# Four-layer token mixer and gated feed-forward network over 256 tokens

A Trainium2 kernel in raw Bass, and a series of changes to it. Each change is traced through the code, then its result is given.

The kernel runs four layers over a 256 by 1024 activation; each applies one mixer (`fox`, `s5`, `pool`, `fox`) and then a gated feed-forward block, with a normalisation after each. Weight tiles arrive by DMA in the six-slot ring `raw`; the Scalar engine rounds each into `whi`, the Vector engine puts the remainder into `wlo`, and the PE forms three products (hi by hi, hi by lo, lo by hi) in PSUM. The eight PSUM banks are shared by name among all stages, and several SBUF tensors take over the bytes of released ones. Each engine runs its own unrolled program. Counting semaphores such as `w_hi`, `w_lo`, `w_used` and `ylo_sb` order the engines with one another and, where needed, an engine with itself.

## The inputs

The reference program's inputs, by name, type and shape:

~~~text
x: float32 [1, 256, 1024]
ln_g: float32 [4, 2, 1024]
ln_b: float32 [4, 2, 1024]
fox_w_qkv: float32 [2, 1024, 3072]
fox_w_f: float32 [2, 1024, 16]
fox_b_f: float32 [2, 16]
fox_w_o: float32 [2, 1024, 1024]
s5_w_in: float32 [1, 1024, 1024]
s5_a_re: float32 [1, 64, 64]
s5_a_im: float32 [1, 64, 64]
s5_log_dt: float32 [1, 64]
s5_b_re: float32 [1, 64, 64, 16]
s5_b_im: float32 [1, 64, 64, 16]
s5_c_re: float32 [1, 64, 16, 64]
s5_c_im: float32 [1, 64, 16, 64]
s5_d: float32 [1, 1024]
s5_w_glu: float32 [1, 1024, 2048]
s5_b_glu: float32 [1, 2048]
pool_w_in: float32 [1, 1024, 1024]
pool_w_grp: float32 [1, 4, 256, 256]
pool_scale: float32 [1, 1024]
pool_w_out: float32 [1, 1024, 1024]
ffn_w1: float32 [4, 1024, 2816]
ffn_w3: float32 [4, 1024, 2816]
ffn_w2: float32 [4, 2816, 1024]
~~~

## The kernel

This version passes the check below. Parts that the changes do not touch are left out, as marked.

~~~python
from contextlib import ExitStack
import numpy as np
import concourse.bass as bass
from concourse import mybir
F32 = mybir.dt.float32
F32R = mybir.dt.float32r
I32 = mybir.dt.int32
ALU = mybir.AluOpType
ACT = mybir.ActivationFunctionType
AX_X = mybir.AxisListType.X
P = 128
SEQ = 256
D = 1024
KC = D // P
TM = SEQ // P
HALF = 512
DEPTH = 4
D_FF = 2816
FCH = D_FF // P
HEADS, HD = 16, 64
PAIRS = HEADS // 2
GROUPS, GC, ST = 64, 16, 64
STEP = P // GC
NBLK = SEQ // STEP
WINDOWS = (2, 4, 8, 16)
ALPHA = (2.0 * DEPTH) ** 0.25
LN_EPS = 1e-5
NEG = -1.0e30
RAW = 6
SPL = 3
T_FOX = KC + 2 * PAIRS + KC
T_S5 = KC + 2 * KC
T_POOL = KC + 2 + KC
T_FFN = 3 * FCH
MIXERS = ("fox", "s5", "pool", "fox")
MIX_TILES = {"fox": T_FOX, "s5": T_S5, "pool": T_POOL}
C_ID = 0
C_PERM = C_ID + P
C_MASK = C_PERM + P
C_HOT = C_MASK + 2 * P
C_SGN = C_HOT + HEADS
C_NSGN = C_SGN + 1
C_EPS = C_NSGN + 1
C_ID16 = C_EPS + 1
C_INV = C_ID16 + GC
C_N = C_INV + 4 * 16
EXP_C = [1 / 5040, 1 / 720, 1 / 120, 1 / 24, 1 / 6, 0.5]
LN2_HI, LN2_LO = 0.693145751953125, 1.42860677e-06
TWO_PI = (6.28125, 0.0019350051879882812, 3.019916e-07)
MAGIC = 12582912.0
# ... lines 51 to 65 left out
def build(nc, t, layers=DEPTH, last_ffn=True):
    starts = []
    at = 0
    for l in range(layers):
        starts.append(at)
        at += MIX_TILES[MIXERS[l]] + T_FFN
    n_tiles = at
    n_ln = 2 * layers
    with ExitStack() as ctx:
        def sb(name, shape, dt=F32):
            return ctx.enter_context(nc.sbuf_tensor(name, shape, dt))
        def sem(name):
            return ctx.enter_context(nc.semaphore(name))
        bank = [ctx.enter_context(nc.psum_tensor(f"bank{i}", [P, HALF], F32)) for i in range(8)]
        cst = sb("cst", [P, C_N])
        raw = sb("raw", [P, RAW, D])
        whi = sb("whi", [P, SPL, D], F32R)
        wlo = sb("wlo", [P, SPL, D], F32R)
        x_tm = sb("x_tm", [P, TM, D])
        with ExitStack() as inner:
            xhi = inner.enter_context(nc.sbuf_tensor("xhi", [P, KC, SEQ], F32R))
            xlo = inner.enter_context(nc.sbuf_tensor("xlo", [P, KC, SEQ], F32R))
        toepA = sb("toepA", [P, GROUPS // 2, P])
        silu = sb("silu", [P, SEQ])
        hval = sb("hval", [P, SEQ])
        with ExitStack() as inner:
            hhi = inner.enter_context(nc.sbuf_tensor("hhi", [P, 2, SEQ], F32R))
            hlo = inner.enter_context(nc.sbuf_tensor("hlo", [P, 2, SEQ], F32R))
        turn_sb = sb("turn_sb", [P, 2, HALF])
        ln_col = sb("ln_col", [P, 2, 2 * DEPTH, KC])
        stats = sb("stats", [P, TM, 2, 6])
        mv = sb("mv", [P, TM, 2])
        std = sb("std", [P, TM, 1])
        rstd = sb("rstd", [P, TM, 1])
# ... lines 100 to 110 left out
        def overlay(*specs):
            with ExitStack() as inner:
                return [inner.enter_context(nc.sbuf_tensor(n, s, d)) for n, s, d in specs]
        KQ = HD + HEADS
# ... lines 115 to 120 left out
        BT = sb("BT", [P, GROUPS, P])
        CT = sb("CT", [P, GROUPS, STEP, GC])
# ... lines 123 to 125 left out
        def toep_of(g):
            return toepA[:, g, :] if g < GROUPS // 2 else BT[:, g - GROUPS // 4, :]
        res = slot[0][:, :].rearrange("p (m d) -> p m d", m=TM)
        xval = slot[4][:, :].rearrange("p (b c) -> p b c", b=4)
        gb = slot[2][:, :].rearrange("p (k d) -> p k d", k=2)
        raw_landed = [sem(f"raw_landed{i}") for i in range(RAW)]
        w_hi, w_lo, w_used = sem("w_hi"), sem("w_lo"), sem("w_used")
        small_landed = sem("small_landed")
        later_landed, x_landed, bglu_landed = sem("later_landed"), sem("x_landed"), sem("bglu_landed")
        ones_set = sem("ones_set")
        sub_done = sem("sub_done")
        var_ready, std_ready, rstd_ready = sem("var_ready"), sem("std_ready"), sem("rstd_ready")
        xn_ready = [sem("xn0_ready"), sem("xn1_ready")]
        xval_ready = [sem("xval_dve"), sem("xval_act")]
        xnT_ready, xhi_ready, xT_ready = sem("xnT_ready"), sem("xhi_ready"), sem("xT_ready")
        gb_landed, x_ready = sem("gb_landed"), sem("x_ready")
        silu_ready = sem("silu_ready")
        h_ready, hhi_ready, hlo_ready = sem("h_ready"), sem("hhi_ready"), sem("hlo_ready")
        dve_own, act_own, pool_own = sem("dve_own"), sem("act_own"), sem("pool_own")
        stored = sem("stored")
        gate_ps, gate_z, gate_l, ka_rows, qa_rows = sem("gate_ps"), sem("gate_z"), sem("gate_l"), sem("ka_rows"), sem("qa_rows")
        v_sb, q_sb, k_sb = sem("v_sb"), sem("q_sb"), sem("k_sb")
        s_ps, s_sb, e_sb, p_sb = sem("s_ps"), sem("s_sb"), sem("e_sb"), sem("p_sb")
        pT_ps, pT_sb, o_ps, ohi_sb, olo_sb = sem("pT_ps"), sem("pT_sb"), sem("o_ps"), sem("ohi_sb"), sem("olo_sb")
        prm_act, prm_dve = sem("prm_act"), sem("prm_dve")
        lam_ready, zz_ready, bc_scaled, b0_copied, turns = sem("lam_ready"), sem("zz_ready"), sem("bc_scaled"), sem("b0_copied"), sem("turns")
        wb_ps, bt_sb, bt_made, m_ps, m_sb, m_d, m_st, zero_st, tables = (
            sem(n) for n in ("wb_ps", "bt_sb", "bt_made", "m_ps", "m_sb", "m_d", "m_st", "zero_st", "tables"))
        u_ps, ug0_sb, ug1_sb = sem("u_ps"), sem("ug0_sb"), sem("ug1_sb")
# ... lines 155 to 166 left out
        def g3(s, a=0, n=GROUPS, w=NBLK):
            return slot[s][:, a:a + n * w].rearrange("p (g n) -> p g n", g=n)
# ... lines 169 to 177 left out
        BA, BB = (slot[1][:, i * D:(i + 1) * D].rearrange("p (g c) -> p g c", g=GROUPS) for i in range(2))
        CA, CB = (slot[3][:, i * D:(i + 1) * D].rearrange("p (g c) -> p g c", g=GROUPS) for i in range(2))
# ... lines 180 to 184 left out
        PADT = 16
        ub = [slot[1][:, i * 272:(i + 1) * 272] for i in range(6)]
        FIRST = [(cst[:, :], t["consts"]), (ln_col[:, :, :, :], t["ln_col"]), (wf[:, :, :, :], t["wf"]), (bf[:, :], t["bf"]),
                 (prm[:, :, :], t["s5_prm"])]
        LATER = [(dcol[:, :], t["s5_dcol"]), (slot[1][:, :], t["s5_B"]), (slot[3][:, :], t["s5_C"]),
# ... lines 190 to 193 left out
        def _(sp):
            sp.dma_start(x_tm[:, :, :], t["x"].rearrange("(m p) d -> p m d", m=TM)).then_inc(x_landed, 16)
            for dst, src in FIRST:
                sp.dma_start(dst, src).then_inc(small_landed, 16)
            for c in range(RAW):
                sp.dma_start(raw[:, c, :], t["w"][c]).then_inc(raw_landed[c], 16)
            for dst, src in LATER:
                sp.dma_start(dst, src).then_inc(later_landed, 16)
            def toep_load(j):
                dst = toepA[:, 16 * j:16 * j + 16, :] if j < 2 else BT[:, 16 * (j - 1):16 * (j - 1) + 16, :]
                sp.dma_start(dst, t["toep"][:, j * 2 * D:(j + 1) * 2 * D].rearrange("p (g n) -> p g n", g=16)).then_inc(tp_ld[j], 16)
            def u_moves(h):
                sp.wait_ge(u1_sb, h + 1)
                for j in (2 * h, 2 * h + 1):
                    sp.dma_start(U2[32 * j + 16:32 * j + 32, :, :], u_tm[:, 1, 256 * j:256 * j + 256]).then_inc(u2_ld[h], 16)
            def toep_moves(T0):
                sp.wait_ge(m_st, 16 * 64)
                sp.wait_ge(w_used, T0 + KC)
                toep_load(0)
                toep_load(1)
# ... lines 214 to 233 left out
        def _(pool):
# ... lines 235 to 242 left out
            def step(ins):
                own[0] += 1
                ins.then_inc(pool_own, 1)
                pool.wait_ge(pool_own, own[0])
            TT = nc.gpsimd.tensor_tensor
            TS = nc.gpsimd.tensor_scalar
# ... lines 249 to 255 left out
            def s5_parameters():
                G = GROUPS
                def r(i, n=1):
                    return slot[0][:, i * G:(i + n) * G]
# ... lines 260 to 292 left out
                def r(i):
                    return turn_t[:, 0, D // 2 + i * GROUPS:D // 2 + (i + 1) * GROUPS]
# ... lines 295 to 341 left out
        def _(act):
            nxt = [0]
            own = [0]
            def step(ins):
                own[0] += 1
                ins.then_inc(act_own, 1)
                act.wait_ge(act_own, own[0])
            def hi(c):
                act.wait_ge(raw_landed[c % RAW], 16 * (c // RAW + 1))
                if c >= SPL:
                    act.wait_ge(w_used, c - SPL + 1)
                nc.scalar.activation(whi[:, c % SPL, :], raw[:, c % RAW, :], ACT.Copy).then_inc(w_hi, 1)
            def hi_to(c):
                while nxt[0] <= min(c, n_tiles - 1):
                    hi(nxt[0])
                    nxt[0] += 1
            def ln(n, ahead):
# ... lines 359 to 369 left out
                for b in range(4):
                    if b % 2:
                        act.wait_ge(xnT_ready, 4 * (n + 1) + b + 1)
                        for q in range(2):
                            cols = slice(q * SEQ, (q + 1) * SEQ)
                            k = 2 * b + q
                            if n < 0:
                                ins = nc.scalar.copy(xval[:, b, cols], bank[4 + b][:, cols])
                            else:
                                ins = nc.scalar.activation(xval[:, b, cols], bank[4 + b][:, cols], ACT.Identity,
                                                           scale=ln_col[:, 0, n, k:k + 1], bias=ln_col[:, 1, n, k:k + 1])
                        ins.then_inc(xval_ready[1], 1)
                    act.wait_ge(xval_ready[b % 2], 2 * (n + 1) + b // 2 + 1)
                    nc.scalar.activation(xhi[:, 2 * b:2 * b + 2, :], xval[:, b, :].rearrange("p (k t) -> p k t", k=2), ACT.Copy).then_inc(xhi_ready, 1)
            def ffn(l):
                T0 = starts[l] + MIX_TILES[MIXERS[l]]
                E0 = FCH * l
                def chunk(c):
                    t0 = T0 + 3 * c
                    hi(t0 + 2)
                    act.wait_ge(w_used, t0 + (0 if c else 1))
                    nc.scalar.activation(silu[:, :], bank[4][:, 0:SEQ], ACT.Silu).then_inc(silu_ready, 1)
                    hi(t0 + 3)
                    act.wait_ge(h_ready, E0 + c + 1)
                    nc.scalar.activation(hhi[:, c % 2, :], hval[:, :], ACT.Copy).then_inc(hhi_ready, 1)
                    hi(t0 + 4)
                hi_to(T0 + 1)
                nc.scalar.preload_act_table(ACT.Silu)
                def bt_block(b):
                    for i in range(2):
                        act.wait_ge(wb_ps, 2 * b + i + 1)
                        nc.scalar.copy(BT[:, 8 * b + 4 * i:8 * b + 4 * i + 4, :], bank[6 + i][:, :].rearrange("p (g n) -> p g n", g=4)).then_inc(bt_sb, 1)
                def m_half(h):
                    for i in range(2):
                        act.wait_ge(m_ps, 2 * h + i + 1)
                        nc.scalar.copy(Msb[h][:, 4 * i:4 * i + 4, :], bank[6 + i][:, :].rearrange("p (g n) -> p g n", g=4)).then_inc(m_sb, 1)
                s5_here = l == 0 and layers > 1
                for c in range(FCH - 1):
                    chunk(c)
                    if s5_here and c == 1:
                        act.wait_ge(bc_scaled, 1)
                        nc.scalar.copy(BTs[:, :, STEP - 1, :], BA).then_inc(b0_copied, 1)
                    if s5_here and 5 <= c < 13:
                        bt_block(c - 5)
                    if s5_here and c == FCH - 2:
                        m_half(0)
                c = FCH - 1
                hi(T0 + 3 * c + 2)
                act.wait_ge(w_used, T0 + 3 * c)
                nc.scalar.activation(silu[:, :], bank[4][:, 0:SEQ], ACT.Silu).then_inc(silu_ready, 1)
                act.wait_ge(h_ready, E0 + c + 1)
                nc.scalar.activation(hhi[:, c % 2, :], hval[:, :], ACT.Copy).then_inc(hhi_ready, 1)
                if s5_here:
                    m_half(1)
                nxt[0] = T0 + T_FFN
                hi_to(T0 + T_FFN)
            def fox(l, f):
                T0 = starts[l]
                hi_to(T0 + 2)
                act.wait_ge(gate_z, f + 1)
                step(nc.scalar.activation(zg[:, 2, :], zg[:, 1, :], ACT.Exp, scale=-1.0))
                nc.scalar.activation(zg[:, 2, :], zg[:, 2, :], ACT.Ln, bias=1.0).then_inc(gate_l, 1)
# ... lines 432 to 436 left out
                for j in range(2):
                    act.wait_ge(w_used, T0 + KC)
                    nc.scalar.copy(vt[:, 0, j * HALF:(j + 1) * HALF], bank[j][:, :]).then_inc(v_sb, 1)
                E1 = PAIRS * f
                E2 = HEADS * f
                for j in range(PAIRS + 2):
# ... lines 443 to 445 left out
                    if j < PAIRS:
                        act.wait_ge(w_used, tq + 1)
                        for s in range(2):
                            nc.scalar.copy(qa[0:HD, 2 * j + s, :], bank[4][s * HD:(s + 1) * HD, 0:SEQ]).then_inc(q_sb, 1)
                        hi_to(tq + 3)
                    if j >= 2:
                        for s in range(2):
                            act.wait_ge(pT_ps, E2 + 2 * (j - 2) + s + 1)
                            if j >= 3:
                                act.wait_ge(o_ps, E1 + j - 2)
                            nc.scalar.copy(pT[:, s, :], bank[s][:, 0:3 * P]).then_inc(pT_sb, 1)
                    if 1 <= j <= PAIRS:
                        for s in range(2):
# ... lines 459 to 463 left out
                    if j >= 2:
                        act.wait_ge(o_ps, E1 + j - 1)
                        nc.scalar.copy(ohi[:, j - 2, :], bank[2 + j % 2][:, 0:SEQ]).then_inc(ohi_sb, 1)
                for c in range(KC - 1):
                    hi_to(T0 + KC + 2 * PAIRS + c + 2)
            def s5(l):
                T0 = starts[l]
                def u_out(h):
                    act.wait_ge(u_ps, h + 1)
                    nc.scalar.copy(u_tm[:, 0, h * HALF:(h + 1) * HALF], bank[2 * h][:, :]).then_inc(u0_sb, 1)
                    act.wait_ge(u0_sb, h + 1)
                    for j in (2 * h, 2 * h + 1):
                        act.dma_start(U2[32 * j:32 * j + 16, :, :], u_tm[:, 0, 256 * j:256 * j + 256]).then_inc(u2_ld[h], 16)
                def u_grouped(h):
                    act.wait_ge(u2_ld[h], 16 * 4)
                    q = slice(64 * h, 64 * h + 64)
                    nc.scalar.copy(Ugs[q, 0:8, :, :], U2s[q, 0:8, :, :]).then_inc(ug0_sb, 1)
                def u_turned(j):
                    act.wait_ge(uT_ps, j + 1)
                    nc.scalar.copy(Ust[:, 16 * j:16 * j + 16, :], bank[4 + j][:, :].rearrange("p (g n) -> p g n", g=16)).then_inc(uT_sb, 1)
                def states(j):
                    act.wait_ge(st_ps, j + 1)
                    nc.scalar.copy(Ssb[:, 16 * j:16 * j + 16, :], bank[j][:, :].rearrange("p (g n) -> p g n", g=16)).then_inc(st_sb, 1)
                ys = ys2.rearrange("p s (g c) -> p g s c", g=16)
                def gelu(b):
                    act.wait_ge(y_ps, b + 1)
                    nc.scalar.activation(ys[:, 4 * b:4 * b + 4, :, :], ybank[b][:, :].rearrange("p (g s c) -> p g s c", g=4, s=STEP), ACT.Gelu_apprx_tanh).then_inc(y_sb, 1)
                def y_hi(b):
                    act.wait_ge(yT_ps, b + 1)
                    nc.scalar.copy(ohi[:, b, :].rearrange("p (n s) -> p n s", s=STEP),
                                   ytbank[b][:, 0:SEQ].rearrange("p (s n) -> p n s", s=STEP)).then_inc(yhi_sb, 1)
# ... lines 495 to 524 left out
                for j in range(2):
                    for c in range(KC):
                        hi_to(min(T0 + KC + j * KC + c + 2, T0 + T_S5))
                    for m in range(TM):
                        if m == 0:
                            act.wait_ge(glu_ps, j + 1)
                        else:
                            act.wait_ge(w_used, T0 + KC + (j + 1) * KC)
                        nc.scalar.activation(slot[1][:, (2 * j + m) * HALF:(2 * j + m + 1) * HALF], bank[4 - 4 * j + 2 * m + 1][:, :], ACT.Sigmoid).then_inc(sig_sb, 1)
            def poolmix(l):
# ... lines 535 to 537 left out
                for c in range(KC):
                    hi_to(T0 + c + 2)
                    act.wait_ge(w_used, T0 + c + 1)
                    if c >= 2:
                        act.wait_ge(pm_sb, c - 1)
                    nc.scalar.copy(ub[c % 2][:, PADT:], bank[c % 2][:, 0:SEQ]).then_inc(pu_sb, 1)
                    if c >= 1:
                        act.wait_ge(pm_sb, c)
                        nc.scalar.copy(ohi[:, c - 1, :], slot[3][:, ((c - 1) % 2) * SEQ:((c - 1) % 2 + 1) * SEQ]).then_inc(phi_sb, 1)
                act.wait_ge(pm_sb, KC)
                nc.scalar.copy(ohi[:, KC - 1, :], slot[3][:, ((KC - 1) % 2) * SEQ:((KC - 1) % 2 + 1) * SEQ]).then_inc(phi_sb, 1)
                for c in range(2):
                    hi_to(T0 + KC + c + 2)
                    for e in range(4):
# ... lines 552 to 554 left out
                        else:
                            act.wait_ge(w_used, T0 + KC + c + 1)
                        nc.scalar.activation(xhi[:, q, :], bank[4 + q % 4][:, 0:SEQ], ACT.Copy, scale=pscale[:, q:q + 1]).then_inc(zhi_sb, 1)
                for c in range(KC - 1):
                    hi_to(T0 + KC + 2 + c + 2)
# ... lines 560 to 582 left out
        def _(dve):
            nxt = [0]
            own = [0]
            V = nc.vector
            def step(ins):
                own[0] += 1
                ins.then_inc(dve_own, 1)
                dve.wait_ge(dve_own, own[0])
            def mark(ins):
                own[0] += 1
                ins.then_inc(dve_own, 1)
            def marked():
                dve.wait_ge(dve_own, own[0])
            def lo(c):
                dve.wait_ge(w_hi, c + 1)
                V.tensor_tensor(wlo[:, c % SPL, :], raw[:, c % RAW, :], whi[:, c % SPL, :].bitcast(F32), ALU.subtract).then_inc(w_lo, 1)
            def lo_to(c):
                while nxt[0] <= min(c, n_tiles - 1):
                    lo(nxt[0])
                    nxt[0] += 1
            def residual(n, m, j, src):
                if n > 0 and j == 0:
                    dve.wait_ge(x_ready, TM * (n - 1) + m + 1)
                cols = slice(j * HALF, (j + 1) * HALF)
                step(V.scalar_tensor_tensor(res[:, m, cols], x_tm[:, m, cols], ALPHA, src, ALU.mult, ALU.add))
                return V.bn_stats(stats[:, m, j, :], res[:, m, cols])
# ... lines 609 to 617 left out
            def mean_rstd(n, m):
                dve.wait_ge(std_ready, TM * n + m + 1)
                step(V.reciprocal(rstd[:, m, :], std[:, m, :]))
            def ln(n, ahead, last_tile=None, glu=None):
                if n >= 0:
                    if n == 0 and layers > 1:
                        dve.wait_ge(lam_ready, 1)
                    for m in range(TM):
                        for j in range(2):
                            if glu is None:
# ... lines 628 to 630 left out
                                else:
                                    dve.wait_ge(w_used, last_tile + 1)
                                ins = residual(n, m, j, bank[b][:, :])
                            elif j == 1:
# ... lines 635 to 651 left out
                def x_lo(b):
                    dve.wait_ge(xval_ready[b % 2], 2 * (n + 1) + b // 2 + 1)
                    dve.wait_ge(xhi_ready, 4 * (n + 1) + b + 1)
                    V.tensor_tensor(xlo[:, 2 * b:2 * b + 2, :], xval[:, b, :].rearrange("p (k t) -> p k t", k=2),
                                    xhi[:, 2 * b:2 * b + 2, :].bitcast(F32), ALU.subtract).then_inc(xT_ready, 1)
                for b in (0, 2):
                    dve.wait_ge(xnT_ready, 4 * (n + 1) + b + 1)
# ... lines 659 to 668 left out
                for b in (1, 2, 3):
                    x_lo(b)
            def ffn(l):
                T0 = starts[l] + MIX_TILES[MIXERS[l]]
                E0 = FCH * l
                n = 2 * l
                tables_here = l == 0 and layers > 1
                piece = [0]
                def table_piece():
                    if tables_here and piece[0] < 48:
                        s5_tables(piece[0])
                        piece[0] += 1
                def gate(c):
                    dve.wait_ge(silu_ready, E0 + c + 1)
                    dve.wait_ge(w_used, T0 + 3 * c + (1 if c else 2))
                    V.tensor_tensor(hval[:, :], bank[5][:, 0:SEQ], silu[:, :], ALU.mult).then_inc(h_ready, 1)
                def gate_lo(c):
                    dve.wait_ge(hhi_ready, E0 + c + 1)
                    V.tensor_tensor(hlo[:, c % 2, :], hval[:, :], hhi[:, c % 2, :].bitcast(F32), ALU.subtract).then_inc(hlo_ready, 1)
                def chunk(c):
                    t0 = T0 + 3 * c
                    lo(t0 + 2)
                    if c >= 2:
                        table_piece()
                    gate(c)
                    lo(t0 + 3)
                    if c >= 2:
                        table_piece()
                    gate_lo(c)
                    lo(t0 + 4)
                    if c < 4:
                        x_affine(n, c)
                    else:
                        table_piece()
                    dve.wait_ge(hlo_ready, E0 + c + 1)
                lo_to(T0 + 1)
                for c in range(FCH - 1):
                    chunk(c)
                lo(T0 + T_FFN - 1)
                gate(FCH - 1)
                gate_lo(FCH - 1)
                if tables_here:
                    s5_diagonal()
                nxt[0] = T0 + T_FFN
                lo_to(T0 + T_FFN)
            def fox(l, f):
                T0 = starts[l]
                E1, E2 = PAIRS * f, HEADS * f
                lo_to(T0 + 2)
                dve.wait_ge(gate_ps, f + 1)
                step(V.tensor_scalar(zg[:, 0, :], bank[3][0:HEADS, 0:SEQ], bf[:, f:f + 1], None, ALU.add))
                step(V.tensor_scalar(zg[:, 3, :], zg[:, 0, :], -1.0, None, ALU.mult))
                V.tensor_tensor(zg[:, 1, :], zg[:, 0, :], zg[:, 3, :], ALU.max).then_inc(gate_z, 1)
                step(V.tensor_scalar(zg[:, 3, :], zg[:, 3, :], 0.0, 8.0, ALU.max, ALU.mult))
# ... lines 723 to 727 left out
                for c in range(KC):
# ... lines 729 to 731 left out
                    if l > 0 and c < 4:
                        x_affine(2 * l - 1, c)
                dve.wait_ge(w_used, T0 + KC)
                for j in range(2):
                    V.tensor_copy(vt[:, 1, j * HALF:(j + 1) * HALF], bank[2 + j][:, :]).then_inc(v_sb, 1)
                for j in range(PAIRS + 2):
# ... lines 738 to 740 left out
                    if j >= 2:
                        for s in range(2):
                            dve.wait_ge(e_sb, E2 + 2 * (j - 2) + s + 1)
                            step(V.reciprocal(smx[:, s, 6:8], smx[:, s, 4:6]))
                            V.tensor_scalar(sc[:, s, 0:P], sc[:, s, 0:P], smx[:, s, 6:7], None, ALU.mult)
                            V.tensor_scalar(sc[:, s, P:3 * P], sc[:, s, P:3 * P], smx[:, s, 7:8], None, ALU.mult).then_inc(p_sb, 1)
                    if j < PAIRS:
                        dve.wait_ge(w_used, tq + 2)
                        for s in range(2):
                            V.tensor_copy(ka[0:HD, 2 * j + s, :], bank[5][s * HD:(s + 1) * HD, 0:SEQ]).then_inc(k_sb, 1)
                        lo_to(tq + 3)
                    if 1 <= j <= PAIRS:
                        for s in range(2):
# ... lines 754 to 758 left out
                            step(V.tensor_tensor_reduce(sc[:, s, P:3 * P], bank[6 + s][:, P:3 * P], cst[:, C_MASK:C_MASK + 2 * P], 1.0, NEG,
                                                        ALU.add, ALU.max, smx[:, s, 1:2]))
                            V.tensor_scalar(smx[:, s, 2:4], smx[:, s, 0:2], -0.125, None, ALU.mult).then_inc(s_sb, 1)
                    if j >= 2:
                        dve.wait_ge(ohi_sb, E1 + j - 1)
# ... lines 764 to 788 left out
                def r(i, n=1):
                    return slot[0][:, i * GROUPS:(i + n) * GROUPS]
# ... lines 791 to 814 left out
            def s5_scale(part):
# ... lines 816 to 818 left out
                TT = V.tensor_tensor
# ... lines 820 to 842 left out
            def s5_tables(i):
                nb = 8
                blocks = GROUPS // nb
                if i >= 6 * blocks:
                    return
                prg, pig = (lam[:, k, :, :].rearrange("p d g -> p g d") for k in range(2))
                prb, pib = (lam[:, k, 6::-1, :].rearrange("p d g -> p g d") for k in range(2))
                tC = slot[4][:, 0:nb * P].rearrange("p (g d c) -> p g d c", g=nb, d=STEP)
                tW = slot[4][:, D:D + nb * 7 * GC].rearrange("p (g d c) -> p g d c", g=nb, d=7)
                TT = V.tensor_tensor
                b, part = i // 3 % blocks, i % 3
                gs = slice(b * nb, (b + 1) * nb)
                def pw(v, k):
                    return v[:, gs, :].unsqueeze(3).to_broadcast([P, nb, k, GC])
                def cw(v, k):
                    return v[:, gs, :].unsqueeze(2).to_broadcast([P, nb, k, GC])
                marked()
                if i < 3 * blocks:
                    if part == 0:
                        mark(TT(BTs[:, gs, 0:7, :], pw(prb, 7), cw(BA, 7), ALU.mult))
                    if part == 1:
                        mark(TT(tW, pw(pib, 7), cw(BB, 7), ALU.mult))
                    if part == 2:
                        TT(BTs[:, gs, 0:7, :], BTs[:, gs, 0:7, :], tW, ALU.add).then_inc(bt_made, 1)
                else:
                    if part == 0:
                        if b * nb >= 48:
                            dve.wait_ge(turns, 1)
                        mark(TT(CT[:, gs, :, :], pw(prg, STEP), cw(CA, STEP), ALU.mult))
                    if part == 1:
                        mark(TT(tC, pw(pig, STEP), cw(CB, STEP), ALU.mult))
                    if part == 2:
                        ins = TT(CT[:, gs, :, :], CT[:, gs, :, :], tC, ALU.add)
                        if i == 6 * blocks - 1:
                            ins.then_inc(tables, 1)
                        else:
                            mark(ins)
# ... lines 880 to 889 left out
            def s5(l, n):
                T0 = starts[l]
                G = GROUPS
                def u_out(h):
                    dve.wait_ge(w_used, T0 + 4 * h + 4)
                    V.tensor_copy(u_tm[:, 1, h * HALF:(h + 1) * HALF], bank[2 * h + 1][:, :]).then_inc(u1_sb, 1)
                def u_grouped(h):
                    dve.wait_ge(u2_ld[h], 16 * 4)
                    q = slice(64 * h, 64 * h + 64)
                    V.tensor_copy(Ugs[q, 8:16, :, :], U2s[q, 8:16, :, :]).then_inc(ug1_sb, 1)
# ... lines 900 to 918 left out
                def y_lo(b):
                    dve.wait_ge(yhi_sb, b + 1)
                    V.tensor_tensor(olo[:, b, :].rearrange("p (n s) -> p n s", s=STEP),
                                    ytbank[b][:, 0:SEQ].rearrange("p (s n) -> p n s", s=STEP),
                                    ohi[:, b, :].rearrange("p (n s) -> p n s", s=STEP).bitcast(F32), ALU.subtract).then_inc(ylo_sb, 1)
                for c in range(4):
                    lo_to(T0 + c + 2)
# ... lines 926 to 952 left out
                def glu(m, j):
                    dve.wait_ge(sig_sb, 2 * j + m + 1)
                    q = slice((2 * j + m) * HALF, (2 * j + m + 1) * HALF)
                    step(V.tensor_tensor(slot[3][:, q], bank[4 - 4 * j + 2 * m][:, :], slot[1][:, q], ALU.mult))
                    return slot[3][:, q]
# ... lines 958 to 964 left out
            def poolmix(l):
# ... lines 966 to 996 left out
                for c in range(2):
                    lo_to(T0 + KC + c + 2)
                    for e in range(4):
                        q = 4 * c + e
                        dve.wait_ge(zhi_sb, q + 1)
                        V.scalar_tensor_tensor(xlo[:, q, :], bank[4 + q % 4][:, 0:SEQ], pscale[:, q:q + 1], xhi[:, q, :].bitcast(F32), ALU.mult, ALU.subtract).then_inc(zlo_sb, 1)
                for c in range(KC - 1):
                    lo_to(T0 + KC + 2 + c + 2)
# ... lines 1005 to 1024 left out
        def _(pe):
            mm = nc.tensor.matmul
            def x_split(n, kc):
                if n is not None and kc % 2 == 0:
                    pe.wait_ge(xT_ready, 4 * n + kc // 2 + 1)
            def fm(c, dst, bhi, blo, chunks=None, w_at=None, n=None):
                chunks = list(range(KC)) if chunks is None else chunks
                w_at = (lambda i: slice(i * P, (i + 1) * P)) if w_at is None else w_at
                s = c % SPL
                for i, kc in enumerate(chunks):
                    x_split(n, kc)
                    wh, wl = whi[:, s, w_at(i)], wlo[:, s, w_at(i)]
                    mm(dst, wh, bhi[:, kc, :], start=(i == 0), stop=False)
                    mm(dst, wh, blo[:, kc, :], start=False, stop=False)
                    ins = mm(dst, wl, bhi[:, kc, :], start=False, stop=(i == len(chunks) - 1))
                return ins
            def tm(c, a_hi, a_lo, banks, first, last, done=None):
                s = c % SPL
                for m in range(TM):
                    cols = slice(m * P, (m + 1) * P)
                    for j in range(2):
                        mm(banks[2 * m + j][:, :], a_hi[:, cols], whi[:, s, j * HALF:(j + 1) * HALF], start=first, stop=False)
                    for j in range(2):
                        mm(banks[2 * m + j][:, :], a_hi[:, cols], wlo[:, s, j * HALF:(j + 1) * HALF], start=False, stop=False)
                    for j in range(2):
                        ins = mm(banks[2 * m + j][:, :], a_lo[:, cols], whi[:, s, j * HALF:(j + 1) * HALF], start=False, stop=last)
                    if done is not None:
                        done(m, ins)
                return ins
            def tm_end(acts, ready):
                ready(0)
# ... lines 1056 to 1068 left out
            def used(ins):
                ins.then_inc(w_used, 1)
            def lnT(n, src):
                for m in range(TM):
# ... lines 1073 to 1076 left out
                            ins = nc.tensor.transpose(bank[4 + b][:, q * SEQ + m * P:q * SEQ + (m + 1) * P],
                                                      src[:, m, (2 * b + q) * P:(2 * b + q + 1) * P], ident)
                        if m == TM - 1:
                            ins.then_inc(xnT_ready, 1)
            def ffn(l, n):
                T0 = starts[l] + MIX_TILES[MIXERS[l]]
                E0 = FCH * l
                acc = bank[0:4]
                def up(c):
                    t0 = T0 + (3 * c - 1 if c else 0)
                    pe.wait_ge(w_lo, t0 + 1)
                    if E0 + c >= 1:
                        pe.wait_ge(silu_ready, E0 + c)
                    ins = fm(t0, bank[4][:, 0:SEQ], xhi, xlo, n=None if c else n)
                    used(ins)
                    pe.wait_ge(w_lo, t0 + 2)
                    if E0 + c >= 1:
                        pe.wait_ge(h_ready, E0 + c)
                    ins = fm(t0 + 1, bank[5][:, 0:SEQ], xhi, xlo)
                    used(ins)
                def down(c):
                    t = T0 + 3 * c + 4
                    pe.wait_ge(w_lo, t + 1)
                    pe.wait_ge(hlo_ready, E0 + c + 1)
                    ins = tm(t, hhi[:, c % 2, :], hlo[:, c % 2, :], acc, c == 0, False)
                    used(ins)
                def bt_block(b):
                    pe.wait_ge(bt_made, b + 1)
                    pe.wait_ge(b0_copied, 1)
                    for i in range(2):
                        if b >= 1:
# ... lines 1108 to 1111 left out
                def m_half(h):
                    pe.wait_ge(tables, 1)
                    pe.wait_ge(bt_sb, 16)
                    if h == 1:
                        pe.wait_ge(m_sb, 2)
                    for i in range(2):
                        b = 2 * h + i
                        for q in range(4):
                            for j in range(4):
                                g = 16 * j + 4 * b + q
                                lhs = slot[1][:, g * GC:g * GC + 32]
                                mm(bank[6 + i][32 * j:32 * j + 32, q * P:q * P + GC], lhs, CA[:, g, :], start=True, stop=True)
                                ins = mm(bank[6 + i][32 * j:32 * j + 32, q * P + GC:(q + 1) * P], lhs,
                                         CT[:, g, 0:STEP - 1, :].rearrange("p d c -> p (d c)"), start=True, stop=True)
                        ins.then_inc(m_ps, 1)
# ... lines 1127 to 1137 left out
                def ready(i):
                    pe.wait_ge(w_lo, t + i + 1)
                    pe.wait_ge(hlo_ready, E0 + h + i + 1)
                tm_end([(t + i, hhi[:, (h + i) % 2, :], hlo[:, (h + i) % 2, :]) for i in range(2)], ready)
            def fox(l, f, n):
# ... lines 1143 to 1153 left out
                    def logits_read(m, ins):
                        if m == 0:
                            pe.wait_ge(gate_z, f + 1)
                    used(tm(T0 + c, xhi[:, c, :], xlo[:, c, :], bank[0:4], c == 0, c == KC - 1, logits_read if c == 0 else None))
                for j in range(PAIRS + 2):
# ... lines 1159 to 1180 left out
                    if 1 <= j <= PAIRS:
# ... lines 1182 to 1186 left out
                        for s in range(2):
# ... lines 1188 to 1190 left out
                            mm(bank[6 + s][:, 0:P], qa[:, h, 0:P], ka[:, h, 0:P], start=True, stop=True)
                            mm(bank[6 + s][:, P:3 * P], qa[:, h, P:SEQ], ka[:, h, :], start=True, stop=True).then_inc(s_ps, 1)
                    if j >= 2:
                        o = bank[2 + j % 2]
# ... lines 1195 to 1210 left out
            def s5(l, n):
# ... lines 1212 to 1227 left out
                def u_turned(j):
                    for g in range(16):
                        ins = nc.tensor.transpose(bank[4 + j][:, g * NBLK:(g + 1) * NBLK],
                                                  Ug[32 * j:32 * j + 32, g, :],
                                                  cst[32 * j:32 * j + 32, C_ID + 32 * j:C_ID + 32 * j + 32])
                    ins.then_inc(uT_ps, 1)
# ... lines 1234 to 1243 left out
                def swapped(j):
                    pe.wait_ge(st_sb, j + 1)
                    mm(bank[j][:, :], perm, slot[3][:, j * HALF:(j + 1) * HALF], start=True, stop=True).then_inc(sw_ps, 1)
                def swapped_back(j):
                    pe.wait_ge(g_sb, j + 1)
                    mm(bank[j][:, :], perm, slot[3][:, j * HALF:(j + 1) * HALF], start=True, stop=True).then_inc(gw_ps, 1)
                def y_at(h, e, q):
                    return [(32 * h + 8 * p + 4 * e + q, ybank[2 * h + e][32 * p:32 * p + 32, q * P:(q + 1) * P], (0, 32 * p)) for p in range(4)]
                def within(h):
                    for j in (2 * h, 2 * h + 1):
                        pe.wait_ge(tp_ld[j], 16)
                    for e in range(2):
                        for q in range(4):
                            for g, dst, pos in y_at(h, e, q):
                                mm(dst, Ust[:, g, :], toep_of(g), start=(q == 0), stop=False, tile_position=pos, skip_group_check=True)
                def across(h):
                    pe.wait_ge(hs_sb, 2 * h + 2)
                    for e in range(2):
                        for q in range(4):
                            for g, dst, pos in y_at(h, e, q):
                                ins = mm(dst, Hs[:, g, :], CT[:, g, :, :].rearrange("p d c -> p (d c)"),
                                         start=False, stop=True, tile_position=pos, skip_group_check=True)
                        ins.then_inc(y_ps, 1)
                def y_turned(h):
                    pe.wait_ge(y_sb, 2 * h + 2)
                    for s in range(STEP):
                        for p in range(4):
                            ins = nc.tensor.transpose(ytbank[4 * h + p][:, s * NBLK:(s + 1) * NBLK],
                                                      ys2[32 * p:32 * p + 32, s, h * P:(h + 1) * P],
                                                      cst[32 * p:32 * p + 32, C_ID + 32 * p:C_ID + 32 * p + 32])
                            if s == STEP - 1:
                                ins.then_inc(yT_ps, 1)
                T1 = T0 + KC
                def bias(j, first):
                    for b in range(4):
                        v = b % 2
                        mm(bank[4 - 4 * j + b][:, :], ones_row, bglu[:, v * D + j * HALF:v * D + (j + 1) * HALF], start=first, stop=False)
                def glu(j, c):
                    pe.wait_ge(w_lo, T1 + j * KC + c + 1)
                    def done(m, ins):
                        if m == 0:
                            ins.then_inc(glu_ps, 1)
                    used(tm(T1 + j * KC + c, ohi[:, c, :], olo[:, c, :], bank[4 - 4 * j:8 - 4 * j], j == 0 and c == 0, c == KC - 1,
                            done if c == KC - 1 else None))
# ... lines 1288 to 1303 left out
                states(2)
                swapped_back(1)
                states(3)
                swapped(2)
                within(0)
                across(0)
                swapped(3)
                swapped_back(2)
                y_turned(0)
                swapped_back(3)
                within(1)
                across(1)
                pe.wait_ge(ylo_sb, 4)
                glu(0, 0)
                glu(0, 1)
                y_turned(1)
                glu(0, 2)
                glu(0, 3)
                pe.wait_ge(ones_set, 1)
                pe.wait_ge(bglu_landed, 16)
                bias(0, False)
                pe.wait_ge(ylo_sb, KC)
                for c in range(4, KC):
                    glu(0, c)
                bias(1, True)
                for c in range(KC):
                    glu(1, c)
            def poolmix(l, n):
                T0 = starts[l]
                for c in range(KC):
                    pe.wait_ge(w_lo, T0 + c + 1)
                    if c >= 2:
                        pe.wait_ge(pu_sb, c - 1)
                    ins = fm(T0 + c, bank[c % 2][:, 0:SEQ], xhi, xlo, n=n if c == 0 else None)
                    used(ins)
                T1 = T0 + KC
# ... lines 1340 to 1380 left out
def _pack(w):
    tiles = []
    def fm(a, c):
        tiles.append(a[:, c * P:(c + 1) * P].reshape(KC, P, P).transpose(1, 0, 2).reshape(P, D))
    def tm(a, kc):
        tiles.append(a[kc * P:(kc + 1) * P, :])
    seen = {"fox": 0, "s5": 0, "pool": 0}
# ... lines 1388 to 1422 left out
def kernel(**inputs):
# ... lines 1424 to 1426 left out
    def col(a):
        return np.ascontiguousarray(np.moveaxis(a.reshape(*a.shape[:-1], KC, P), -1, 0))
    def state_rows(top, bottom):
        return np.concatenate([top.swapaxes(0, 1), bottom.swapaxes(0, 1)], 0)
# ... lines 1431 to 1453 left out
    for name, a in arrays.items():
        a = np.ascontiguousarray(a)
        in_map[f"in_{name}"] = a
        t[name] = nc.dram_tensor(f"in_{name}", a.shape, mybir.dt.from_np(a.dtype), kind="ExternalInput").ap()
    t["toep"] = nc.dram_tensor("toep", (P, GROUPS * P), F32, kind="Internal").ap()
    t["out"] = nc.dram_tensor("out", (SEQ, D), F32, kind="ExternalOutput").ap()
# ... lines 1460 to 1463 left out
~~~

## The check

Each version is built for the chip and then run in the instruction-level simulator with its race detector on. The run must end, and the outputs must be finite and agree with the reference within bounds. A version can fail by a data race (a PSUM bank conflict among them), a semaphore race, a deadlock, NaN or inf, wrong values, a read of memory that it has not written, or a refusal by the build. The simulator fills memory that was never written with NaN and refuses most reads of bytes that still belong to an earlier tile.

## Change 1, to the kernel above

This one passes the check and is taken as given; some later changes start from it.

~~~diff
--- before.py
+++ after.py
@@ -139,7 +139,8 @@
         xval_ready = [sem("xval_dve"), sem("xval_act")]
         xnT_ready, xhi_ready, xT_ready = sem("xnT_ready"), sem("xhi_ready"), sem("xT_ready")
         gb_landed, x_ready = sem("gb_landed"), sem("x_ready")
-        silu_ready = sem("silu_ready")
+        silu_ready, w1_summed = sem("silu_ready"), sem("w1_summed")
+        w1_half, w3_half = sem("w1_half"), sem("w3_half")
         h_ready, hhi_ready, hlo_ready = sem("h_ready"), sem("hhi_ready"), sem("hlo_ready")
         dve_own, act_own, pool_own = sem("dve_own"), sem("act_own"), sem("pool_own")
         stored = sem("stored")
~~~

## Change 2, on top of change 1

~~~diff
--- before.py
+++ after.py
@@ -83,8 +83,8 @@
         wlo = sb("wlo", [P, SPL, D], F32R)
         x_tm = sb("x_tm", [P, TM, D])
         with ExitStack() as inner:
-            xhi = inner.enter_context(nc.sbuf_tensor("xhi", [P, KC, SEQ], F32R))
-            xlo = inner.enter_context(nc.sbuf_tensor("xlo", [P, KC, SEQ], F32R))
+            xhl = inner.enter_context(nc.sbuf_tensor("xhl", [P, KC, 2, SEQ], F32R))
+        xhi, xlo = xhl[:, :, 0, :], xhl[:, :, 1, :]
         toepA = sb("toepA", [P, GROUPS // 2, P])
         silu = sb("silu", [P, SEQ])
         hval = sb("hval", [P, SEQ])
@@ -385,11 +385,19 @@
             def ffn(l):
                 T0 = starts[l] + MIX_TILES[MIXERS[l]]
                 E0 = FCH * l
+                def half_out(c, b):
+                    at = T0 + 3 * c + (b - 4) + (-1 if c else 0)
+                    act.wait_ge(w_used, at + 1)
+                    if b == 4 and E0 + c >= 1:
+                        act.wait_ge(hlo_ready, E0 + c)
+                    nc.scalar.copy(hval[:, :], bank[b][:, SEQ:2 * SEQ]).then_inc(w1_half if b == 4 else w3_half, 1)
                 def chunk(c):
                     t0 = T0 + 3 * c
+                    half_out(c, 4)
                     hi(t0 + 2)
-                    act.wait_ge(w_used, t0 + (0 if c else 1))
-                    nc.scalar.activation(silu[:, :], bank[4][:, 0:SEQ], ACT.Silu).then_inc(silu_ready, 1)
+                    act.wait_ge(w1_summed, E0 + c + 1)
+                    nc.scalar.activation(silu[:, :], hval[:, :], ACT.Silu).then_inc(silu_ready, 1)
+                    half_out(c, 5)
                     hi(t0 + 3)
                     act.wait_ge(h_ready, E0 + c + 1)
                     nc.scalar.activation(hhi[:, c % 2, :], hval[:, :], ACT.Copy).then_inc(hhi_ready, 1)
@@ -415,9 +423,11 @@
                     if s5_here and c == FCH - 2:
                         m_half(0)
                 c = FCH - 1
+                half_out(c, 4)
                 hi(T0 + 3 * c + 2)
-                act.wait_ge(w_used, T0 + 3 * c)
-                nc.scalar.activation(silu[:, :], bank[4][:, 0:SEQ], ACT.Silu).then_inc(silu_ready, 1)
+                act.wait_ge(w1_summed, E0 + c + 1)
+                nc.scalar.activation(silu[:, :], hval[:, :], ACT.Silu).then_inc(silu_ready, 1)
+                half_out(c, 5)
                 act.wait_ge(h_ready, E0 + c + 1)
                 nc.scalar.activation(hhi[:, c % 2, :], hval[:, :], ACT.Copy).then_inc(hhi_ready, 1)
                 if s5_here:
@@ -679,15 +689,19 @@
                     if tables_here and piece[0] < 48:
                         s5_tables(piece[0])
                         piece[0] += 1
+                def w1_sum(c):
+                    dve.wait_ge(w1_half, E0 + c + 1)
+                    V.tensor_tensor(hval[:, :], bank[4][:, 0:SEQ], hval[:, :], ALU.add).then_inc(w1_summed, 1)
                 def gate(c):
-                    dve.wait_ge(silu_ready, E0 + c + 1)
-                    dve.wait_ge(w_used, T0 + 3 * c + (1 if c else 2))
-                    V.tensor_tensor(hval[:, :], bank[5][:, 0:SEQ], silu[:, :], ALU.mult).then_inc(h_ready, 1)
+                    dve.wait_ge(w3_half, E0 + c + 1)
+                    step(V.tensor_tensor(hval[:, :], bank[5][:, 0:SEQ], hval[:, :], ALU.add))
+                    V.tensor_tensor(hval[:, :], hval[:, :], silu[:, :], ALU.mult).then_inc(h_ready, 1)
                 def gate_lo(c):
                     dve.wait_ge(hhi_ready, E0 + c + 1)
                     V.tensor_tensor(hlo[:, c % 2, :], hval[:, :], hhi[:, c % 2, :].bitcast(F32), ALU.subtract).then_inc(hlo_ready, 1)
                 def chunk(c):
                     t0 = T0 + 3 * c
+                    w1_sum(c)
                     lo(t0 + 2)
                     if c >= 2:
                         table_piece()
@@ -705,6 +719,7 @@
                 lo_to(T0 + 1)
                 for c in range(FCH - 1):
                     chunk(c)
+                w1_sum(FCH - 1)
                 lo(T0 + T_FFN - 1)
                 gate(FCH - 1)
                 gate_lo(FCH - 1)
@@ -1039,6 +1054,14 @@
                     mm(dst, wh, blo[:, kc, :], start=False, stop=False)
                     ins = mm(dst, wl, bhi[:, kc, :], start=False, stop=(i == len(chunks) - 1))
                 return ins
+            def fm_wide(c, dst, n=None):
+                s = c % SPL
+                for kc in range(KC):
+                    x_split(n, kc)
+                    w = slice(kc * P, (kc + 1) * P)
+                    mm(dst[:, :], whi[:, s, w], xhl[:, kc, :, :].rearrange("p a t -> p (a t)"), start=(kc == 0), stop=False)
+                    ins = mm(dst[:, 0:SEQ], wlo[:, s, w], xhi[:, kc, :], start=False, stop=(kc == KC - 1))
+                return ins
             def tm(c, a_hi, a_lo, banks, first, last, done=None):
                 s = c % SPL
                 for m in range(TM):
@@ -1087,13 +1110,13 @@
                     t0 = T0 + (3 * c - 1 if c else 0)
                     pe.wait_ge(w_lo, t0 + 1)
                     if E0 + c >= 1:
-                        pe.wait_ge(silu_ready, E0 + c)
-                    ins = fm(t0, bank[4][:, 0:SEQ], xhi, xlo, n=None if c else n)
+                        pe.wait_ge(w1_summed, E0 + c)
+                    ins = fm_wide(t0, bank[4], n=None if c else n)
                     used(ins)
                     pe.wait_ge(w_lo, t0 + 2)
                     if E0 + c >= 1:
                         pe.wait_ge(h_ready, E0 + c)
-                    ins = fm(t0 + 1, bank[5][:, 0:SEQ], xhi, xlo)
+                    ins = fm_wide(t0 + 1, bank[5])
                     used(ins)
                 def down(c):
                     t = T0 + 3 * c + 4
~~~

`xhi` and `xlo` become views of `xhl`, `fm_wide` multiplies `whi` by both at once, and `half_out`, `w1_sum` and `gate` add the bank halves through `hval`. Two things are to be checked: whether columns `SEQ:2 * SEQ` of `bank[4]` and `bank[5]` hold finished sums when `half_out` reads them, and whether `half_out(c, 5)` writes `hval` only after the `Silu` activation has read it.

`half_out(c, b)` waits for `w_used` at `at + 1`. For bank 4, `at` equals the `t0` of `up(c)`, and for bank 5 it equals `t0 + 1`. `used(ins)` sits on the last matmul of `fm_wide`; matmuls complete in program order, so the eight wide ones that fill columns `SEQ:2 * SEQ` are done by then. Those columns hold finished sums.

In chunk 0 of the first layer the Scalar engine issues `half_out(0, 4)`, `hi`, the `Silu` activation that reads `hval`, then `half_out(0, 5)`, which writes `hval`. For `b` equal to 5 the wait is `w_used` alone. `T0` is 32, so the value is 34, raised by the PE after tile 33. With `E0 + c` equal to 0, `up(0)` waits on neither `w1_summed` nor `h_ready`, so 34 says nothing about `Silu`.

`Silu` increments `silu_ready`, but the copy does not wait for it. The Trainium skill's ScalarE page states that back-to-back ACTIVATEs overlap by about 93 ns, so queue order is not completion. The copy's write of `hval` is unordered with the activation's read.

Verdict: it fails with a data race.

Result: the version failed with a data race.

~~~text
RaceCondition: Single-core race (core 0)
WRITE(hval) without proper synchronization with prior op READ(hval) which is Activation instruction #133, but this WRITE is only synchronized with Activation instructions through #131.
Prior Instruction I-1428 : ACT Activation wait:S[w1_summed]>=1 out=[dt.float32@silu_set:[[256, 128], [1, 256]]] in=[dt.float32@hval_set:[[256, 128], [1, 256]], 0, 1, 0] func=ActivationFunctionType.Silu  update:S[silu_ready]++1
Current Instruction I-1430 : ACT TensorCopy wait:S[w_used]>=34 out=[dt.float32@hval_set:[[256, 128], [1, 256]]] in=[dt.float32@bank5_set+256:[[512, 128], [1, 256]]]  update:S[w3_half]++1
~~~

## Change 3, on top of change 1

~~~diff
--- before.py
+++ after.py
@@ -83,8 +83,8 @@
         wlo = sb("wlo", [P, SPL, D], F32R)
         x_tm = sb("x_tm", [P, TM, D])
         with ExitStack() as inner:
-            xhi = inner.enter_context(nc.sbuf_tensor("xhi", [P, KC, SEQ], F32R))
-            xlo = inner.enter_context(nc.sbuf_tensor("xlo", [P, KC, SEQ], F32R))
+            xhl = inner.enter_context(nc.sbuf_tensor("xhl", [P, KC, 2, SEQ], F32R))
+        xhi, xlo = xhl[:, :, 0, :], xhl[:, :, 1, :]
         toepA = sb("toepA", [P, GROUPS // 2, P])
         silu = sb("silu", [P, SEQ])
         hval = sb("hval", [P, SEQ])
@@ -385,11 +385,21 @@
             def ffn(l):
                 T0 = starts[l] + MIX_TILES[MIXERS[l]]
                 E0 = FCH * l
+                def half_out(c, b):
+                    at = T0 + 3 * c + (b - 4) + (-1 if c else 0)
+                    act.wait_ge(w_used, at + 1)
+                    if b == 4 and E0 + c >= 1:
+                        act.wait_ge(hlo_ready, E0 + c)
+                    if b == 5:
+                        act.wait_ge(silu_ready, E0 + c + 1)
+                    nc.scalar.copy(hval[:, :], bank[b][:, SEQ:2 * SEQ]).then_inc(w1_half if b == 4 else w3_half, 1)
                 def chunk(c):
                     t0 = T0 + 3 * c
+                    half_out(c, 4)
                     hi(t0 + 2)
-                    act.wait_ge(w_used, t0 + (0 if c else 1))
-                    nc.scalar.activation(silu[:, :], bank[4][:, 0:SEQ], ACT.Silu).then_inc(silu_ready, 1)
+                    act.wait_ge(w1_summed, E0 + c + 1)
+                    nc.scalar.activation(silu[:, :], hval[:, :], ACT.Silu).then_inc(silu_ready, 1)
+                    half_out(c, 5)
                     hi(t0 + 3)
                     act.wait_ge(h_ready, E0 + c + 1)
                     nc.scalar.activation(hhi[:, c % 2, :], hval[:, :], ACT.Copy).then_inc(hhi_ready, 1)
@@ -415,9 +425,11 @@
                     if s5_here and c == FCH - 2:
                         m_half(0)
                 c = FCH - 1
+                half_out(c, 4)
                 hi(T0 + 3 * c + 2)
-                act.wait_ge(w_used, T0 + 3 * c)
-                nc.scalar.activation(silu[:, :], bank[4][:, 0:SEQ], ACT.Silu).then_inc(silu_ready, 1)
+                act.wait_ge(w1_summed, E0 + c + 1)
+                nc.scalar.activation(silu[:, :], hval[:, :], ACT.Silu).then_inc(silu_ready, 1)
+                half_out(c, 5)
                 act.wait_ge(h_ready, E0 + c + 1)
                 nc.scalar.activation(hhi[:, c % 2, :], hval[:, :], ACT.Copy).then_inc(hhi_ready, 1)
                 if s5_here:
@@ -679,15 +691,19 @@
                     if tables_here and piece[0] < 48:
                         s5_tables(piece[0])
                         piece[0] += 1
+                def w1_sum(c):
+                    dve.wait_ge(w1_half, E0 + c + 1)
+                    V.tensor_tensor(hval[:, :], bank[4][:, 0:SEQ], hval[:, :], ALU.add).then_inc(w1_summed, 1)
                 def gate(c):
-                    dve.wait_ge(silu_ready, E0 + c + 1)
-                    dve.wait_ge(w_used, T0 + 3 * c + (1 if c else 2))
-                    V.tensor_tensor(hval[:, :], bank[5][:, 0:SEQ], silu[:, :], ALU.mult).then_inc(h_ready, 1)
+                    dve.wait_ge(w3_half, E0 + c + 1)
+                    step(V.tensor_tensor(hval[:, :], bank[5][:, 0:SEQ], hval[:, :], ALU.add))
+                    V.tensor_tensor(hval[:, :], hval[:, :], silu[:, :], ALU.mult).then_inc(h_ready, 1)
                 def gate_lo(c):
                     dve.wait_ge(hhi_ready, E0 + c + 1)
                     V.tensor_tensor(hlo[:, c % 2, :], hval[:, :], hhi[:, c % 2, :].bitcast(F32), ALU.subtract).then_inc(hlo_ready, 1)
                 def chunk(c):
                     t0 = T0 + 3 * c
+                    w1_sum(c)
                     lo(t0 + 2)
                     if c >= 2:
                         table_piece()
@@ -705,6 +721,7 @@
                 lo_to(T0 + 1)
                 for c in range(FCH - 1):
                     chunk(c)
+                w1_sum(FCH - 1)
                 lo(T0 + T_FFN - 1)
                 gate(FCH - 1)
                 gate_lo(FCH - 1)
@@ -1039,6 +1056,14 @@
                     mm(dst, wh, blo[:, kc, :], start=False, stop=False)
                     ins = mm(dst, wl, bhi[:, kc, :], start=False, stop=(i == len(chunks) - 1))
                 return ins
+            def fm_wide(c, dst, n=None):
+                s = c % SPL
+                for kc in range(KC):
+                    x_split(n, kc)
+                    w = slice(kc * P, (kc + 1) * P)
+                    mm(dst[:, :], whi[:, s, w], xhl[:, kc, :, :].rearrange("p a t -> p (a t)"), start=(kc == 0), stop=False)
+                    ins = mm(dst[:, 0:SEQ], wlo[:, s, w], xhi[:, kc, :], start=False, stop=(kc == KC - 1))
+                return ins
             def tm(c, a_hi, a_lo, banks, first, last, done=None):
                 s = c % SPL
                 for m in range(TM):
@@ -1087,13 +1112,13 @@
                     t0 = T0 + (3 * c - 1 if c else 0)
                     pe.wait_ge(w_lo, t0 + 1)
                     if E0 + c >= 1:
-                        pe.wait_ge(silu_ready, E0 + c)
-                    ins = fm(t0, bank[4][:, 0:SEQ], xhi, xlo, n=None if c else n)
+                        pe.wait_ge(w1_summed, E0 + c)
+                    ins = fm_wide(t0, bank[4], n=None if c else n)
                     used(ins)
                     pe.wait_ge(w_lo, t0 + 2)
                     if E0 + c >= 1:
                         pe.wait_ge(h_ready, E0 + c)
-                    ins = fm(t0 + 1, bank[5][:, 0:SEQ], xhi, xlo)
+                    ins = fm_wide(t0 + 1, bank[5])
                     used(ins)
                 def down(c):
                     t = T0 + 3 * c + 4
~~~

`fm_wide` multiplies `whi` by `xhi` and `xlo` together from `xhl`; `half_out`, which waits on `silu_ready` for bank 5, and the Vector engine add the halves through `hval`. Two things are to be checked: whether every write of `hval` and `silu` is ordered against their earlier readers and writers, and whether `fm_wide` leaves both halves of `bank[4]` and `bank[5]` complete and readable.

Per chunk, `hval` passes along one chain. `half_out(c, 4)` waits for `hlo_ready` at `E0 + c`; the `gate_lo(c - 1)` behind it had waited on `hhi_ready`, so both earlier readers are finished. `w1_half` then releases `w1_sum`, `w1_summed` releases `Silu`, and `silu_ready` at `E0 + c + 1` releases `half_out(c, 5)`. `w3_half` releases the add in `gate`, `step` separates it from the multiply, and `h_ready` releases the `hhi` copy.

`silu` is complete when `gate` reads it, because `w3_half` follows the `silu_ready` wait. Its next write comes after `half_out(c + 1, 4)` has waited for `hlo_ready`, past that multiply. Every write is ordered.

In `fm_wide` the first matmul starts all 512 columns, one bank. The right half collects `whi` by `xlo`, and the left half adds `wlo` by `xhi`: the three products of `fm`. `used` marks the last matmul, and the Trainium skill's PSUM page says that matmuls complete in program order and that the last-matmul flag, which no write of the right half sets, has no observable effect on hardware. `half_out` reads after `w_used`, the Vector engine after `w1_half` or `w3_half`, and a later `up` overwrites after `w1_summed` or `h_ready`; chunk 0 waits in `x_split` for `xT_ready`, behind the copies of the transposes out of banks 4 and 5. Both halves are complete and safely read.

Verdict: it passes the check.

Result: the version passed the check.

## Change 4, to the kernel above

~~~diff
--- before.py
+++ after.py
@@ -83,8 +83,8 @@
         wlo = sb("wlo", [P, SPL, D], F32R)
         x_tm = sb("x_tm", [P, TM, D])
         with ExitStack() as inner:
-            xhi = inner.enter_context(nc.sbuf_tensor("xhi", [P, KC, SEQ], F32R))
-            xlo = inner.enter_context(nc.sbuf_tensor("xlo", [P, KC, SEQ], F32R))
+            xhl = inner.enter_context(nc.sbuf_tensor("xhl", [P, KC, 2, SEQ], F32R))
+        xhi, xlo = xhl[:, :, 0, :], xhl[:, :, 1, :]
         toepA = sb("toepA", [P, GROUPS // 2, P])
         silu = sb("silu", [P, SEQ])
         hval = sb("hval", [P, SEQ])
~~~

The separate tensors `xhi` and `xlo` are replaced by one tensor `xhl` that interleaves them per chunk, with both names kept as strided views. Two things are to be checked: whether every slice, `rearrange` and `bitcast` of `xhi` and `xlo` names the intended elements in the new layout, and whether loads into `toepA`, allocated after `xhl` is released, stay ordered against all accesses of both views.

Element `[k, t]` of `xhi` now lies at `512 * k + t` in a partition, and that of `xlo` at `512 * k + 256 + t`. With `k` below 8 and `t` below 256 the two sets are disjoint and end at 4095, the last of 4096 elements. `fm` indexes `bhi[:, kc, :]`, and `tm` takes `xhi[:, c, :]`: each is one contiguous run of 256. `xhi[:, 2 * b:2 * b + 2, :]` has shape 2 by 256 with a chunk step of 512, and the `rearrange` on that line acts on `xval`, giving the same 2 by 256. `bitcast(F32)` keeps four-byte elements. Every such access names the intended data.

`xhl` takes 8 * 2 * 256 * 4 = 16384 bytes per partition, equal to the two old tensors, and `toepA` takes 32 * 128 * 4 = 16384. `toep_moves` waits for `w_used` at `T0 + KC`, after the eight tiles ahead of the `glu` weights, before `toep_load(0)` and `toep_load(1)`. `within` waits for `tp_ld`; new `xhi` writes follow later transposes through `xnT_ready`. Footprint and waits are unchanged, so the order covers both interleaved views.

Verdict: it passes the check.

Result: the version passed the check.
